# A change to a kernel

A Trainium2 kernel in raw Bass. Each change is traced through the code before it is run; then its result is given, and at the end why.

## The inputs

From the reference program:

~~~python
D_MODEL = 1024
BATCH = 1
SEQ = 1024
DEPTH = 2
DEC_BATCH = 8
DEC_SEQ = 1
PAST_LEN = 2048
PAGE_SIZE = 128
N_MIXERS = 2
HEAD_DIM = 64
RWKV_HEADS = D_MODEL // HEAD_DIM
DECAY_LORA = 64
AAA_LORA = 64
GATE_LORA = 128
N_MIX_VEC = 6
ATT_HEADS = D_MODEL // HEAD_DIM
KV_HEADS = 4
GROUP = ATT_HEADS // KV_HEADS
WINDOW = 128
ATT_BLOCK = 128
ROPE_DIM = HEAD_DIM // 4
ROPE_THETA = 500000.0
D_FF = 4 * D_MODEL
N_RWKV = (DEPTH + N_MIXERS - 1) // N_MIXERS
N_ATTN = DEPTH // N_MIXERS
NORM_EPS = 1e-6
LNX_EPS = 64e-5
N_ADA = 6
kernel_name = 'rwkv7_swa_sink_hybrid_decode_step'
~~~

The reference program's inputs, by name, type and shape:

~~~text
x_prompt: float32 [1, 1024, 1024]
x_sample: float32 [8, 1, 1024]
c_prompt: float32 [1, 1024]
c_sample: float32 [8, 1024]
state_wkv: float32 [1, 8, 16, 64, 64]
state_shift: float32 [1, 8, 1024]
cache_k: float32 [1, 8, 128, 4, 64]
cache_v: float32 [1, 8, 128, 4, 64]
norm1_g: float32 [2, 1024]
norm2_g: float32 [2, 1024]
ada_w: float32 [2, 1024, 6144]
ada_b: float32 [2, 6144]
mlp_up: float32 [2, 1024, 4096]
mlp_down: float32 [2, 4096, 1024]
final_g: float32 [1024]
rw_mix: float32 [1, 6, 1024]
rw_wr: float32 [1, 1024, 1024]
rw_wk: float32 [1, 1024, 1024]
rw_wv: float32 [1, 1024, 1024]
rw_wo: float32 [1, 1024, 1024]
rw_w0: float32 [1, 1024]
rw_w1: float32 [1, 1024, 64]
rw_w2: float32 [1, 64, 1024]
rw_a0: float32 [1, 1024]
rw_a1: float32 [1, 1024, 64]
rw_a2: float32 [1, 64, 1024]
rw_g1: float32 [1, 1024, 128]
rw_g2: float32 [1, 128, 1024]
rw_kk: float32 [1, 1024]
rw_ka: float32 [1, 1024]
rw_rk: float32 [1, 16, 64]
rw_lnx_g: float32 [1, 1024]
rw_lnx_b: float32 [1, 1024]
at_wqkv: float32 [1, 1024, 1536]
at_bqkv: float32 [1, 1536]
at_wo: float32 [1, 1024, 1024]
at_sink: float32 [1, 16]
~~~

## The kernel

This version passes the check below. Parts that the changes do not touch are left out, as marked.

~~~python
from contextlib import ExitStack, contextmanager
import numpy as np
import concourse.bass as bass
from concourse import mybir
F32 = mybir.dt.float32
F32R = mybir.dt.float32r
ALU = mybir.AluOpType
ACT = mybir.ActivationFunctionType
AX = mybir.AxisListType.X
D = 1024
DB = D // 128
SEQ = 1024
DEC = 8
NV = 1 + DEC
# ... lines 15 to 78 left out
    def __init__(self, eng, sem, per=0, i=0, base=0):
        self.eng, self.sem, self.n = eng, sem, 0
# ... lines 81 to 88 left out
        self.sems.append(self.nc.alloc_semaphore(name=name))
# ... lines 90 to 101 left out
def build(nc, io):
    with ExitStack() as root:
# ... lines 104 to 111 left out
        net.gain = sb("gain", [128, 4, DB, NV])
# ... lines 113 to 125 left out
        with ExitStack() as high:
# ... lines 127 to 129 left out
            net.raw = high.enter_context(nc.sbuf_tensor("raw", [128, 2, DB, 128], F32))
            with ExitStack() as first:
                net.raw2 = first.enter_context(nc.sbuf_tensor("raw2", [128, 2, DB, 128], F32))
            net.wL = high.enter_context(nc.sbuf_tensor("wL", [128, 2, DB, 128], F32R))
        net.early = lambda q: [net.shared[:, (3 * q + i) * TT:(3 * q + i + 1) * TT] for i in range(3)]
        with ExitStack() as rwkv:
# ... lines 136 to 138 left out
            with ExitStack() as mixed:
# ... lines 140 to 146 left out
                with ExitStack() as lora:
                    with ExitStack() as first:
                        net.kraw = first.enter_context(nc.sbuf_tensor("kvr_raw", [128, 2, DB, 128], F32))
                        net.kwH, net.kwL = (first.enter_context(nc.sbuf_tensor(f"kvr_w{n}", [128, 2, DB, 128], F32R)) for n in "HL")
                    net.lwH, net.lwL = (lora.enter_context(nc.sbuf_tensor(f"lora_w{n}", [128, 2, DB, LORA], F32R)) for n in "HL")
                    with ExitStack() as first:
                        net.s_lateS = nc.alloc_semaphore(name="late_shift")
                        net.X = first.enter_context(nc.sbuf_tensor("X0", [128, DB, TOK], F32))
# ... lines 155 to 173 left out
        with ExitStack() as plain:
            one = [plain.enter_context(nc.sbuf_tensor(f"one{n}", [128, DB, TOK], F32R)) for n in "HL"]
# ... lines 176 to 188 left out
    at = CONST_AT[name]
# ... lines 190 to 195 left out
        sem = lambda name: net.semaphore(f"{tag}_{name}")
        self.ring = ctx.enter_context(nc.sbuf_tensor(f"{tag}_ring", [128, slots, self.GROUP], F32)) if ring is None else ring
        self.strips = [ctx.enter_context(nc.sbuf_tensor(f"{tag}_strip{i}", [128, 512], F32))[:] for i in range(strips)] if strip is None else [strip]
        self.acc = ctx.enter_context(nc.psum_tensor(f"{tag}_acc", [128, 512], F32)) if acc is None else acc
# ... lines 200 to 233 left out
    at = PARAM_AT["ada_b"] + first
# ... lines 235 to 239 left out
    at = PARAM_AT[("norm1_g", "norm2_g")[slot % 2]] + DB * layer
# ... lines 241 to 243 left out
    at = (layer * N_ADA + part) * DB
    return net.mod[:, at:at + DB, :]
def panel_of(w, m):
    return w[:, bass.ds(m, 128)].rearrange("(k p) m -> p k m", p=128)
# ... lines 248 to 250 left out
        first = [(0, 0), (0, 1), (1, 0), (1, 1), (0, 2), (1, 2)] if g == 0 else [(j, t) for j in range(2) for t in range(NT)]
# ... lines 252 to 259 left out
def stage_tail(net, layer):
    nc, io = net.nc, net.io
    up, down = io["mlp_up"][layer], io["mlp_down"][layer]
    wo = io["rw_wo"][0] if layer == 0 else io["at_wo"][0]
    gates = {"o": mod_part(net, layer, 2), "d": mod_part(net, layer, 5)}
    X, HH, HL, GH, GL, raw, wH, wL = net.X, net.HH, net.HL, net.GH, net.GL, net.raw, net.wH, net.wL
# ... lines 266 to 279 left out
    for u, (kind, p, _) in enumerate(order):
# ... lines 281 to 285 left out
    PROMPT = TT - DEC
# ... lines 287 to 292 left out
    with ExitStack() as ctx:
        def sb(name, shape, dt=F32):
            return ctx.enter_context(nc.sbuf_tensor(f"t{layer}_{name}", shape, dt))
        def sem(name):
            return net.semaphore(f"t{layer}_{name}")
# ... lines 298 to 305 left out
        acc = [bank(f"acc{i}") for i in range(4)]
        spare = [bank(f"spare{i}") for i in range(4)]
# ... lines 308 to 310 left out
        s_high, s_low, s_done, s_add, s_smp = sem("high"), sem("low"), sem("done"), sem("add"), sem("smp")
        s_g, s_gh, s_gl = sem("g"), sem("gh"), sem("gl")
        s_relu = sem("relu")
        s_sq, s_first, s_sum, s_one, s_mean, s_root, s_rs = sem("sq"), sem("first"), sem("sum"), sem("one"), sem("mean"), sem("root"), sem("rs")
        s_xn, s_xs, s_xs2, s_aff, s_nh, s_nl = sem("xn"), sem("xs"), sem("xs2"), sem("aff"), sem("nh"), sem("nl")
# ... lines 316 to 545 left out
        def _(act):
# ... lines 547 to 595 left out
            def affine(q):
# ... lines 597 to 599 left out
                gain, shift = (net.param[:, PARAM_AT[x] + b:PARAM_AT[x] + b + 1] for x in ("rw_lnx_g", "rw_lnx_b"))
# ... lines 601 to 707 left out
        def _(dve):
# ... lines 709 to 784 left out
            def squared(i):
                x = gsq[:, i % 3, :]
                dve.wait_ge(s_relu, i + 1)
                dve.tensor_tensor(x, x, x, ALU.mult).then_inc(s_g, 1)
# ... lines 789 to 893 left out
            else:
                for i in range(5, len(TILES)):
# ... lines 896 to 906 stand in the diff
    return [(j, ps, pairs[r - 1] if r else None) for r, (j, ps) in enumerate(pairs)]
def ranges_of(ps):
    return [(t * TT, (t + 1) * TT) for t in range(NT)] if len(ps) == 2 else [(q * TQ, (q + 1) * TQ) for q in (2 * ps[0], 2 * ps[0] + 1)]
def stage_last(net):
    nc, io = net.nc, net.io
    layer = 1
    up, down, wo = io["mlp_up"][layer], io["mlp_down"][layer], io["at_wo"][0]
    gates = {"o": mod_part(net, layer, 2), "d": mod_part(net, layer, 5)}
    gain, shift = net.gain[:, 2 * layer + 1], mod_part(net, layer, 3)
    X, raw, wH, wL, shared = net.X, net.raw, net.wH, net.wL, net.shared
    rounds = mlp_rounds()
    R = len(rounds)
    jobs = [("o", m, q) for q in range(4) for m in range(DB)]
    weights, ends, mids, mid_bank = [], {}, [], {}
    def add_down(r, pair, ps, wide):
        spans = ranges_of(ps)
        for i in range(4):
            weights.append(("d", r, i))
        units = [(m, s) for s in spans for m in range(DB)] if wide else [(m, s) for m in range(DB) for s in spans]
        for n, (m, s) in enumerate(units):
# ... lines 927 to 932 stand in the diff
            for p in ps:
                ends["p", r, name] = len(jobs)
                jobs.append(("p", r, name, p))
        at = len(jobs)
        if mid:
            add_down(r, *mid, False)
# ... lines 939 to 949 stand in the diff
    job_at = {what: u for u, what in enumerate(jobs)}
# ... lines 951 to 955 left out
    for what in jobs:
        added.append((added[-1] if added else 0) + (what[0] in "od"))
    turn, before, piece_at = {}, {}, {}
    for r, (_, ps, _) in enumerate(rounds):
# ... lines 960 to 984 stand in the diff
        s += k
    step_of = {i: (a, z) for i, a, z in step_at.values()}
    with ExitStack() as ctx:
        def sb(name, shape, dt=F32):
            return ctx.enter_context(nc.sbuf_tensor(f"t1_{name}", shape, dt))
        def sem(name):
            return net.semaphore(f"t1_{name}")
        def bank(name):
            return ctx.enter_context(nc.psum_tensor(f"t1_{name}", [128, 512], F32))
        with ExitStack() as under:
            area32 = [under.enter_context(nc.sbuf_tensor(f"t1_plain{i}", [128, n * TQ], F32)) for i, n in enumerate((56, 56, 20))]
        area = [sb(f"area{i}", [128, n * TQ], F32R) for i, n in enumerate((56, 56, 20))]
# ... lines 997 to 1003 stand in the diff
        tmp = [[shared[:, (4 * p + k) * TQ:(4 * p + k + 1) * TQ] for k in range(4)] for p in range(2)]
        sq, rs, sums = tmp[1][0], tmp[1][1:3], [tmp[0][0], tmp[1][3]]
        def pieces(at, of=area):
            return of[at // 56][:, at % 56 * TQ:(at % 56 + 1) * TQ]
        def combined(p, c, i, low, of=area):
# ... lines 1009 to 1012 left out
        def prepared_place(q, k, low):
            n = 8 * low + k
# ... lines 1015 to 1020 stand in the diff
            return combined(p, c, i, 1, area32)
        G = [area[2][:, 8 * low * TQ:(8 + 8 * low) * TQ].rearrange("p (k t) -> p k t", k=2) for low in range(2)]
        spare_units = area32[2][:, 16 * TQ:16 * TQ + 1024]
# ... lines 1024 to 1029 left out
        def wo_place(m):
            if m < 2:
                return [x[:, m] for x in (wH, wL)]
            at = 8 * TQ + (m - 2) * 2048
            return [area[1][:, at + 1024 * low:at + 1024 * low + 1024].rearrange("p (k m) -> p k m", k=DB) for low in range(2)]
# ... lines 1035 to 1048 stand in the diff
        net.retire()
        block = ctx.enter_context(nc.Block())
# ... lines 1051 to 1058 stand in the diff
            def load_up(r, half, second):
                n = 2 * half + second
                if r:
                    sp.wait_ge(s_low, weight_at["p", r - 1, ("P7", "P3", "P5", "P4")[n]] + 1)
# ... lines 1063 to 1065 left out
            def load_down(r, i):
                pair = rounds[r - 1][0]
                if i == 0:
                    sp.wait_ge(s_low, weight_at["p", r - 1, "P6"] + 1)
                elif i == 1:
                    if r > 1:
                        sp.wait_ge(s_low, weight_at["d", r - 1, 3] + 1)
                else:
# ... lines 1074 to 1086 stand in the diff
            load_x(2)
            load_x(3)
            sp.wait_ge(s_done, 3 * DB)
# ... lines 1090 to 1102 left out
            for i, (at, n) in enumerate(TILES):
                sp.wait_ge(s_fy, 2 * i + 2)
                to = io["out_y_prompt"][0, at:at + n] if n == 128 else io["out_y_sample"].rearrange("b o d -> (b o) d")
# ... lines 1106 to 1109 left out
        def _(pool):
            def low(w):
                pool.wait_ge(s_high, w + 1)
                high, to = slot(w)
                pool.tensor_tensor(to, raw_unit(unit_of(weights[w])), high.bitcast(F32), ALU.subtract).then_inc(s_low, 1)
            def down_low(r, i):
                low(weight_at["d", r, i])
# ... lines 1117 to 1123 stand in the diff
                pool.wait_ge(s_unit[2], 16 * (r + 1))
                pool.tensor_tensor(q11, q11, q21, ALU.subtract).then_inc(s_wsum, 1)
# ... lines 1126 to 1145 left out
        def _(pe):
            def three(out, high, low, h, l, begin, end):
                pe.matmul(out, high, h, start=begin, stop=False, skip_group_check=True)
                pe.matmul(out, high, l, start=False, stop=False, skip_group_check=True)
                return pe.matmul(out, low, h, start=False, stop=end, skip_group_check=True)
            def projection(u):
# ... lines 1152 to 1160 left out
                ins.then_inc(s_done, 1)
            def mean_square(q):
                pe.wait_ge(s_sum, (q + 1) * (DB - 1))
                if q:
                    pe.wait_ge(s_mean, q)
# ... lines 1166 to 1201 stand in the diff
                    ins = three(out[:, 0:TQ], high[:, i, :], low[:, i, :], combined(p, c, i, 0), combined(p, c, i, 1), fresh and i == 0, i == 3)
                ins.then_inc(s_done, 1)
            def hidden(u):
                _, r, m, _, (a, z) = jobs[u]
                w, n = weight_at["d", r, m // 2], mid_bank[u]
                s, ps = r - 1, rounds[r - 1][1]
                pe.wait_ge(s_low, w + 1)
# ... lines 1209 to 1228 stand in the diff
                    to = spare[2 * (i % 2) + h][:].rearrange("p (q c) -> p q c", q=4)
                    for q in range(4):
                        ins = pe.transpose(to[0:n, q, :], X[:, 4 * h + q, at:at + n], ident)
# ... lines 1232 to 1250 left out
                finish(i)
        @block.scalar
# ... lines 1253 to 1260 stand in the diff
                    act.wait_ge(s_done, u + 1)
                    if what[0] == "d":
                        act.wait_ge(s_unit[4 + what[2] % 2], 16 * (2 * (what[1] - 1) + what[2] // 2 + 1))
                    elif what[2] in ("P1", "P2", "P4"):
                        act.wait_ge(s_unit[UNIT[what[2]]], 16 * (what[1] + 1))
                    else:
                        act.wait_ge(s_wsum, 4 * what[1] + ("P7", "P5", "P6", "P3").index(what[2]) + 1)
                    act.activation(slot(w)[0], raw_unit(unit_of(what)), ACT.Copy).then_inc(s_high, 1)
# ... lines 1269 to 1272 left out
            def square(u, m, q):
# ... lines 1274 to 1278 left out
                else:
                    if q * (DB - 1) + m > 1:
                        act.wait_ge(s_sum, q * (DB - 1) + m - 1)
                    act.activation(sq, X[:, m, quarter[q]], ACT.Square).then_inc(s_sq, 1)
            def roots(q):
                act.wait_ge(s_mean, q + 1)
                act.activation(rs[q % 2], rs[q % 2], ACT.Sqrt).then_inc(s_root, 1)
            def normed(q, k):
                b, n = ORDER[k], TQ if q < 3 else PROMPT
                x = plain_place(q, b)[:, 0:n]
                act.wait_ge(s_xn, q * DB + k + 1)
# ... lines 1290 to 1301 stand in the diff
                    act.wait_ge(s_done, 4 * DB)
                act.activation(combined(p, c, i, 0), combined(p, c, i, 1, area32), ACT.Copy).then_inc(s_ch, 1)
            def fill(r, x, n=0):
# ... lines 1305 to 1337 stand in the diff
                if i == 0:
                    act.wait_ge(s_gl, PIECES)
                if i >= 2:
                    act.wait_ge(s_fm, 2 * i - 2)
                for h in range(2):
# ... lines 1343 to 1345 left out
                    act.activation(fsq[0:n], spare[2 * s + h][0:n], ACT.Square, accum_out=ss[0:n, s, h:h + 1]).then_inc(s_fsq, 1)
                act.wait_ge(s_fm, 2 * i + 2)
# ... lines 1348 to 1364 stand in the diff
                if q:
# ... lines 1366 to 1399 stand in the diff
                    _, r, m, _, (a, _) = what
                    refill(u)
# ... lines 1402 to 1411 left out
        def _(dve):
            def add_gated(u, out, gate, m, a, z, smps):
                dve.wait_ge(s_done, u + 1)
                e = min(z, SEQ)
                x = X[:, m, a:e]
                ins = dve.scalar_tensor_tensor(out=x, in0=out[:, 0:e - a], scalar=gate[:, m, 0:1], in1=x, op0=ALU.mult, op1=ALU.add)
                if z <= SEQ:
                    ins.then_inc(s_add, 1)
                    return
                dve.wait_ge(s_add, added[u] - 1)
                dve.tensor_tensor(smp[:], out[:, SEQ - a:z - a], gate[:, m, 1:NV], ALU.mult).then_inc(s_smp, 1)
                dve.wait_ge(s_smp, smps)
                dve.tensor_tensor(X[:, m, SEQ:TOK], X[:, m, SEQ:TOK], smp[:], ALU.add).then_inc(s_add, 1)
# ... lines 1425 to 1431 left out
            def mean(q):
                dve.wait_ge(s_one, q + 1)
                dve.tensor_scalar(rs[q % 2], spare[0][:, 0:TQ], 1.0 / D, EPS, ALU.mult, ALU.add).then_inc(s_mean, 1)
# ... lines 1435 to 1437 left out
            def normalise(q, k):
                b = ORDER[k]
                x = plain_place(q, b)
                dve.wait_ge(s_rs, q + 1)
# ... lines 1442 to 1458 stand in the diff
                    ins = dve.tensor_tensor(t3, b22, t3, ALU.subtract)
                elif j == 2:
                    dve.wait_ge(s_t, n - 1)
                    ins = dve.tensor_tensor(t2, b22, t1, ALU.subtract)
                else:
                    dve.wait_ge(s_t, n)
                    ins = dve.tensor_tensor(t4, b21, t2, ALU.subtract)
                ins.then_inc(s_t, 1)
            def combined_low(n):
                p, c, i = n // 28, n % 28 // 4, n % 4
                high, low = combined(p, c, i, 0), combined(p, c, i, 1)
                dve.wait_ge(s_ch, n + 1)
                dve.wait_ge(s_t, 16 * (p + 1))
                dve.tensor_tensor(low, combined(p, c, i, 1, area32), high.bitcast(F32), ALU.subtract).then_inc(s_cl, 1)
            def prepared_low(q, b):
                dve.wait_ge(s_ph, q * DB + b + 1)
                dve.tensor_tensor(prepared_place(q, b, 1), X[:, b, quarter[q]], prepared_place(q, b, 0).bitcast(F32), ALU.subtract).then_inc(s_pl, 1)
            def fill(r, x, n=0):
# ... lines 1477 to 1514 stand in the diff
                dve.wait_ge(s_fsq, 2 * i + 2)
# ... lines 1516 to 1535 left out
            smps = 0
            for u in range(4 * DB):
# ... lines 1538 to 1552 left out
                if q:
                    for k in SPREAD.get(m, ()):
# ... lines 1555 to 1600 stand in the diff
                        if t == 1 and m in (2, 5):
# ... lines 1602 to 1613 left out
        self.eng, self.sem, self.n = eng, sem, 0
# ... lines 1615 to 1622 left out
def stage_front(net):
    nc, io = net.nc, net.io
    X, hx = net.X, net.hx
    with ExitStack() as ctx:
        def sb(name, shape, dt=F32):
            return ctx.enter_context(nc.sbuf_tensor(f"f_{name}", shape, dt))
        def sem(name):
            return net.semaphore(f"f_{name}")
# ... lines 1631 to 1638 left out
        s_const, s_param, s_c, s_xs, s_shift, s_w = sem("const"), sem("param"), sem("c"), sem("xs"), sem("shift"), sem("w")
# ... lines 1640 to 1644 left out
        s_xn, s_pad0, s_gain, s_smp, s_hA, s_hD, s_hi, s_lo, s_pad = sem("xn"), sem("pad0"), sem("gain"), sem("smp"), sem("hA"), sem("hD"), sem("hi"), sem("lo"), sem("pad")
# ... lines 1646 to 1651 left out
        shift = mod_part(net, 0, 0)
        gain = net.gain[:, 0]
# ... lines 1654 to 1698 left out
        def _(pe):
            def turn(what):
# ... lines 1701 to 1917 left out
        self.net, self.which, self.places = net, which, places
        sem = lambda name: net.semaphore(f"{tag}_{name}")
# ... lines 1920 to 1923 left out
        at = DB * self.which[q // DB] + q % DB
# ... lines 1925 to 1934 left out
        at = PARAM_AT["rw_mix"]
# ... lines 1936 to 1950 left out
        def sem(name):
            return net.semaphore(f"lora_{name}")
# ... lines 1953 to 1957 left out
        acc = ctx.enter_context(nc.psum_tensor("lora_accg", [128, NT, 512], F32))
        ps = ctx.enter_context(nc.psum_tensor("lora_ps", [128, NT, 512], F32))
# ... lines 1960 to 2042 left out
            def second(b):
                pe.wait_ge(s_w2, 64)
                pe.wait_ge(s_in, 2 * NT)
                for n in range(NT):
                    q, t = b * NT + n, slice(n * TT, (n + 1) * TT)
                    if q >= 2:
                        pe.wait_ge(s_ow, q - 1)
                    pe.matmul(bank_w(q), w2[0:64, b * 128:(b + 1) * 128], inner[0:64, t], start=True, stop=True).then_inc(s_pw, 1)
                    if q >= 2:
                        pe.wait_ge(s_oa, q - 1)
                    pe.matmul(bank_a(q), w2[64:128, b * 128:(b + 1) * 128], inner[64:128, t], start=True, stop=True, tile_position=(64, 0)).then_inc(s_pa, 1)
# ... lines 2054 to 2184 left out
        def sem(name):
            return net.semaphore(f"kvr_{name}")
        xm = sb("xm", [128, 3, TOK])
        raw, wH, wL = net.kraw, net.kwH, net.kwL
# ... lines 2189 to 2200 left out
        ZX, tmp, T11 = carve(0, 4160, 2), carve(8320, 480, 2), carve(8320, 32, 128)
# ... lines 2202 to 2207 left out
        acc = ctx.enter_context(nc.psum_tensor("kvr_acc", [128, NT, 512], F32))
        ps = ctx.enter_context(nc.psum_tensor("kvr_ps", [128, NT, 512], F32))
# ... lines 2210 to 2213 left out
        s_high, s_low, s_done, s_free, s_freeR, s_used = sem("high"), sem("low"), sem("done"), sem("free"), sem("freeR"), sem("used")
# ... lines 2215 to 2798 left out
        sem = lambda name: net.semaphore(f"step_{name}")
# ... lines 2800 to 2855 left out
        y, sq, one, two = self.y[:], self.t1[:].rearrange("p r d -> p (r d)")[:, 0:HD], self.sa[:, 0:1], self.sa[:, 1:2]
# ... lines 2857 to 2888 left out
        def sem(name):
            return net.semaphore(f"c_{name}")
# ... lines 2891 to 2901 left out
        sb("first", [128, DB * 4 * C + 2 * DB * HD])
# ... lines 2903 to 2930 left out
        at = lambda h: slice(64 * h, 64 * h + 64)
# ... lines 2932 to 3237 left out
        def sem(name):
            return net.semaphore(f"a_{name}")
        X, HH, HL, raw, wH, wL = net.X, net.HH, net.HL, net.raw, net.wH, net.wL
# ... lines 3241 to 3248 left out
        ST, PTs, R, diag = sb("ST", [128, 128]), sb("PTs", [128, 128]), sb("R", [128, WIN + 1]), sb("diag", [128, 128])
# ... lines 3250 to 3256 left out
        acc = ctx.enter_context(nc.psum_tensor("a_acc", [128, 512], F32))
# ... lines 3258 to 3261 left out
        s_raw, s_high, s_low, s_done, s_q = [sem("raw0"), sem("raw1")], sem("high"), sem("low"), sem("done"), sem("q")
# ... lines 3263 to 3269 left out
        at = PARAM_AT["at_bqkv"]
# ... lines 3271 to 3688 left out
~~~

## The check

Each version is built for the chip and then run in the instruction-level simulator with its race detector on. The run must end, and the outputs must be finite and agree with the reference within bounds. A version can fail by a data race, a semaphore race, a deadlock, NaN or inf, wrong values, a read of memory that it has not written, or a refusal by the build. The simulator fills memory that was never written with NaN and refuses most reads of bytes that still belong to an earlier tile. The race detector takes semaphore waits and drains, with what follows from them, as order. Queue order serves between TensorE's matmuls and transposes, except in the row-tile case below; on another engine it does not order a compute instruction's write after an earlier compute instruction's read, whatever the distance. It also counts as data races, when nothing orders them, two engines on one PSUM bank and 32-partition quadrant, reads included; two matmuls from different row tiles of one tiling mode into one bank and quadrant; and two Pool instructions in which different Q7 cores both read or both write the same 16 partitions, the cores being counted from each operand's start partition. A wait on an engine's compute instruction covers its earlier compute instructions. Most reads of SBUF or PSUM bytes last written under another tensor's name are refused, padding included.

## Change 1, to the kernel above

~~~diff
--- before.py
+++ after.py
@@ -896,11 +896,11 @@
                     tile_mean(i)
                     tile_out(i)
 TQ = TOK // 4
-PROLOGUE = 4
+PROLOGUE = 5
 PAIRS = FF_GROUPS * DB // 2
 FIRST, REST = ("P1", "P2"), ("P6", "P7", "P5", "P4", "P3")
 PRODUCTS = FIRST + REST
-QUADS = ("11", "22", "21", "12")
+BANKS = (0, 2, 1, 3)
 def mlp_rounds():
     half = [[(j, (p,)) for j in range(PROLOGUE)] for p in range(2)]
     pairs = half[0] + half[1] + [(j, (0, 1)) for j in range(PROLOGUE, PAIRS)]
@@ -927,6 +927,21 @@
             mid_bank[len(jobs)] = n
             ends["d", r, m // 2] = len(jobs)
             jobs.append(("d", r, m, pair, s))
+    def rest_of(r):
+        if len(rounds[r][1]) == 1:
+            return [(name, rounds[r][1][0]) for name in REST]
+        if r < R - 1:
+            return [(name, p) for name in REST[:3] for p in range(2)] + [(name, p) for p in range(2) for name in REST[3:]]
+        return [("P6", 0), ("P6", 1), ("P7", 0), ("P5", 0), ("P7", 1), ("P4", 0), ("P3", 0), ("P5", 1), ("P4", 1), ("P3", 1)]
+    def lows_at(r, name, p):
+        ps = rounds[r][1]
+        if name == "P6" and p == ps[0]:
+            return [(x, "11") for x in ps]
+        if len(ps) == 1:
+            return {"P4": [(p, "22")], "P3": [(p, "21"), (p, "12")]}.get(name, [])
+        if r < R - 1:
+            return {("P4", 0): [(0, "22"), (1, "22")], ("P3", 0): [(0, "21")], ("P4", 1): [(0, "12")], ("P3", 1): [(1, "21"), (1, "12")]}.get((name, p), [])
+        return {("P7", 1): [(0, "22")], ("P3", 0): [(0, "21")], ("P5", 1): [(0, "12")], ("P4", 1): [(1, "22")], ("P3", 1): [(1, "21"), (1, "12")]}.get((name, p), [])
     for r, (pair, ps, mid) in enumerate(rounds):
         for name in FIRST:
             weights.append(("p", r, name))
@@ -939,11 +954,9 @@
         mids.append((at, len(jobs)))
         for name in REST:
             weights.append(("p", r, name))
-        for names in [(name,) for name in REST[:3]] + [REST[3:]]:
-            for p in ps:
-                for name in names:
-                    ends["p", r, name] = len(jobs)
-                    jobs.append(("p", r, name, p))
+        for name, p in rest_of(r):
+            ends["p", r, name] = len(jobs)
+            jobs.append(("p", r, name, p))
     mids.append((len(jobs), len(jobs) + NT * DB))
     add_down(R, rounds[-1][0], (0, 1), True)
     weight_at = {what: w for w, what in enumerate(weights)}
@@ -960,25 +973,23 @@
         for p in ps:
             before[r, p] = max((s for s in range(r) if p in rounds[s][1]), default=None)
             turn[r, p] = len(turn)
-        for quad in QUADS[:2]:
-            for p in ps:
-                piece_at[r, p, quad] = len(piece_at)
-        for p in ps:
-            for quad in QUADS[2:]:
-                piece_at[r, p, quad] = len(piece_at)
+        for name, p in rest_of(r):
+            for x, quad in lows_at(r, name, p):
+                piece_at[r, x, quad] = len(piece_at)
     PIECES = len(piece_at)
-    relu_at = {}
-    for (_, _, quad), n in piece_at.items():
-        relu_at[n] = relu_at.get(n - 1, 0) + (quad != "11")
+    HALVES = 2 * PROLOGUE
     quarter = [slice(q * TQ, (q + 1) * TQ) for q in range(4)]
     PROMPT = TQ - DEC
     ORDER = (0, 4, 1, 5, 2, 6, 3, 7)
     SPREAD = {1: (0,), 2: (1, 2), 3: (3,), 4: (4,), 5: (5,), 6: (6,), 7: (7,)}
     SUMS = {(2, 3): (0, 2), (2, 4): (2, 4), (2, 5): (4, 7), (2, 6): (7, 10), (2, 7): (10, 12), (3, 0): (12, 16)}
-    LATER = 8 + 16 + 28
+    LOWS = {(3, m): (2 * m - 2, 2 * m) for m in range(1, DB)}
+    LOWS_FIRST = {"P1": (14, 20), "P2": (20, 24), "P6": (24, 28)}
+    NORM, SUM = 8, 12
+    LATER = SUM + 16 + 28
     fills = []
-    for r in range(PROLOGUE):
-        fills += [(r, "d", n, 1) for n in range(1, 2 * DB, 2) if r] + [(r, x, 0, n) for x, n in (("P6", 2 if r else 0), ("P7", 2), ("P5", 2), ("P3", 3))]
+    for r in range(1, PROLOGUE):
+        fills += [(r, "d", n, 1) for n in range(1, 2 * DB, 2)] + [(r, x, 0, 2) for x in ("P6", "P7", "P5")]
     step_at, s = {}, 0
     for i, (r, x, n, k) in enumerate(fills):
         step_at[r, x, n] = (i, min(s, LATER), min(s + k, LATER))
@@ -997,7 +1008,6 @@
         smp, ss, root = sb("smp", [128, DEC]), sb("ss", [128, 2, 2]), sb("root", [128, 2])
         acc = [bank(f"acc{i}") for i in range(4)]
         spare = [bank(f"spare{i}") for i in range(4)]
-        lead = spare[1:3]
         TILES = [(i * 128, 128) for i in range(SEQ // 128)] + [(SEQ, DEC)]
         ident, ones = c_(net, "ident"), c_(net, "ones")
         fg, fsq = shared[:, 0:D], shared[:, D:D + 512]
@@ -1015,6 +1025,25 @@
             if q % 2 == 0:
                 return pieces(56 + n if n < 8 else 120 + n if n < 12 else 100 + n)
             return pieces(116 + n if n < 12 else 36 + n)
+        def panel_raw(m):
+            if m < 4:
+                return raw[:, m % 2]
+            at = 8 * TQ + (m - 4) * 1024
+            return area32[0][:, at:at + 1024].rearrange("p (k m) -> p k m", k=DB)
+        def samples_place(g):
+            at = 8 * (3, 6)[g] + 4
+            return area32[1][:, at * TQ:(at + 4) * TQ].rearrange("p (b t) -> p b t", b=4)[:, :, PROMPT:TQ]
+        def lead(r, p):
+            return spare[1 + p] if r >= HALVES else spare[1]
+        def second(r, p):
+            return spare[3 * p] if r >= HALVES else spare[2]
+        def bank_of(r, name, p):
+            if r >= HALVES:
+                return p if name in ("P6", "P7", "P4") else 2 + p
+            return {"P6": 0, "P7": 1, "P5": 2, "P4": 3, "P3": 2}[name]
+        def tile_of(r, p, quad):
+            places = {"11": 1, "22": 3, "21": 0, "12": 2} if r >= HALVES else {"11": 1, "22": 0, "21": 3, "12": 2}
+            return tmp[p][places[quad]]
         def plain_place(q, b):
             i, p = b % 4, q // 2
             c = (0, 1)[b // 4] if q % 2 == 0 else (3, 6)[b // 4]
@@ -1035,14 +1064,14 @@
         UNIT = {"P1": 0, "P2": 1, "P6": 4, "P7": 0, "P5": 2, "P4": 3, "P3": 1}
         def unit_of(what):
             return 4 + what[2] % 2 if what[0] == "d" else UNIT[what[2]]
-        s_oraw, s_ohigh, s_olow = [sem("oraw0"), sem("oraw1")], sem("ohigh"), sem("olow")
+        s_oraw, s_ohigh, s_olow = [sem(f"oraw{m}") for m in range(4, DB)], sem("ohigh"), sem("olow")
         s_unit, s_high, s_low, s_wsum = [sem(f"unit{n}") for n in range(6)], sem("high"), sem("low"), sem("wsum")
         s_done, s_add, s_smp, s_x = sem("done"), sem("add"), sem("smp"), [sem(f"x{q}") for q in range(4)]
         s_ph, s_pl = sem("ph"), sem("pl")
         s_sq, s_first, s_sum, s_one, s_mean, s_root, s_rs = sem("sq"), sem("first"), sem("sum"), sem("one"), sem("mean"), sem("root"), sem("rs")
         s_xn, s_xs, s_xs2, s_aff = sem("xn"), sem("xs"), sem("xs2"), sem("aff")
         s_t, s_ch, s_cl = sem("t"), sem("ch"), sem("cl")
-        s_p1, s_r11, s_u2, s_u3, s_c22, s_c21, s_c12 = sem("p1"), sem("r11"), sem("u2"), sem("u3"), sem("c22"), sem("c21"), sem("c12")
+        s_r11, s_u2, s_u3, s_c22, s_c21, s_c12 = sem("r11"), sem("u2"), sem("u3"), sem("c22"), sem("c21"), sem("c12")
         s_relu, s_g, s_gh, s_gl = sem("relu"), sem("g"), sem("gh"), sem("gl")
         s_fg, s_ft, s_fsq, s_fm, s_froot, s_finv, s_fy = sem("fg"), sem("ft"), sem("fsq"), sem("fm"), sem("froot"), sem("finv"), sem("fy")
         s_fout = [sem("fout0"), sem("fout1")]
@@ -1051,8 +1080,7 @@
         @block.sync
         def _(sp):
             def out_panel(m):
-                sp.wait_ge(s_olow, m - 3)
-                sp.dma_start(raw[:, m % 2], panel_of(wo, m * 128)).then_inc(s_oraw[m % 2], 16)
+                sp.dma_start(panel_raw(m), panel_of(wo, m * 128)).then_inc(s_oraw[m - 4], 16)
             def load_x(q):
                 sp.wait_ge(s_pl, (q + 1) * DB)
                 sp.dma_start(X[:, :, quarter[q]], net.x_saved[:, :, quarter[q]]).then_inc(s_x[q], 16)
@@ -1074,13 +1102,11 @@
                     sp.wait_ge(s_low, weight_at["d", r, i - 2] + 1)
                 w = down[2 * pair * 128:(2 * pair + 2) * 128, i * 256:(i + 1) * 256].rearrange("(k p) m -> p k m", p=128)
                 sp.dma_start(raw_unit(4 + i % 2).rearrange("p (k m) -> p k m", k=2), w).then_inc(s_unit[4 + i % 2], 16)
-            out_panel(4)
-            out_panel(5)
+            for m in range(4, DB):
+                out_panel(m)
             load_x(0)
-            out_panel(6)
-            out_panel(7)
             load_x(1)
-            sp.wait_ge(s_olow, 6)
+            sp.wait_ge(s_olow, 2)
             for half in range(2):
                 for second in range(2):
                     load_up(0, half, second)
@@ -1117,7 +1143,7 @@
             for m in range(2, DB):
                 pool.wait_ge(s_ohigh, m - 1)
                 high, to = wo_place(m)
-                pool.tensor_tensor(to, raw[:, m % 2], high.bitcast(F32), ALU.subtract).then_inc(s_olow, 1)
+                pool.tensor_tensor(to, panel_raw(m), high.bitcast(F32), ALU.subtract).then_inc(s_olow, 1)
             q11, q12, q21, q22, extra = (raw_unit(n) for n in range(5))
             for r, (_, _, mid) in enumerate(rounds):
                 low(weight_at["p", r, "P1"])
@@ -1166,36 +1192,40 @@
                 pe.matmul(spare[0][:, 0:TQ], ones, sums[q % 2], start=True, stop=True).then_inc(s_one, 1)
             def bank_free(r, n):
                 at, end = mids[r]
-                busy = [u for u in range(at, end) if mid_bank[u] % 4 == n]
+                busy = [u for u in range(at, end) if BANKS[mid_bank[u] % 4] == n]
                 pe.wait_ge(s_add, added[busy[-1]] if busy else 3 * DB + 5 + n)
             def product(u):
                 _, r, name, p = jobs[u]
                 w, n, c = weight_at["p", r, name], turn[r, p], PRODUCTS.index(name)
+                ps = rounds[r][1]
+                half = r < HALVES
                 pe.wait_ge(s_low, w + 1)
                 if name == "P1":
-                    out = lead[p]
-                    if before[r, p] is not None:
+                    out = lead(r, p)
+                    if r > HALVES:
+                        pe.wait_ge(s_c21, turn[before[r, p], p] + 1)
+                    elif r:
+                        pe.wait_ge(s_u2, turn[r, ps[0]])
+                elif name == "P2":
+                    out = second(r, p)
+                    if r > HALVES:
                         pe.wait_ge(s_r11, turn[before[r, p], p] + 1)
-                elif name == "P2":
-                    out = lead[p]
-                    pe.wait_ge(s_p1, n + 1)
-                elif name == "P6":
-                    out = acc[p]
-                    bank_free(r, p)
-                elif name == "P7":
-                    out = acc[p]
-                    pe.wait_ge(s_u2, n + 1)
-                elif name == "P5":
-                    out = acc[2 + p]
-                    bank_free(r, 2 + p)
-                elif name == "P4":
-                    out = acc[p]
-                    pe.wait_ge(s_u3, n + 1)
+                    elif r:
+                        pe.wait_ge(s_r11, turn[r, ps[0]])
+                    if r == HALVES:
+                        pe.wait_ge(s_mean, 4)
                 else:
-                    out = acc[2 + p]
-                    pe.wait_ge(s_c22, n + 1)
+                    out = acc[bank_of(r, name, p)]
+                    if name in ("P6", "P5") or half and name in ("P7", "P4"):
+                        bank_free(r, bank_of(r, name, p))
+                    elif name == "P7":
+                        pe.wait_ge(s_u2, n + 1)
+                    elif name == "P4":
+                        pe.wait_ge(s_u3, n + 1)
+                    else:
+                        pe.wait_ge(s_c22, n + 1)
                 high, low = (x.rearrange("p (k m) -> p k m", k=4) for x in slot(w))
-                fresh = name in ("P1", "P6", "P5")
+                fresh = name in ("P1", "P2", "P6", "P5") or half and name in ("P7", "P4")
                 for i in range(4):
                     if r in (0, PROLOGUE):
                         pe.wait_ge(s_cl, 28 * p + 4 * c + i + 1)
@@ -1209,20 +1239,19 @@
                 blocks = range(a // TQ, (z - 1) // TQ + 1)
                 pe.wait_ge(s_gl, max(piece_at[s, q // 2, x] for q in blocks for x in (("11", "21"), ("12", "22"))[q % 2]) + 1)
                 if n < 4:
-                    pe.wait_ge(s_c21, turn[s, ps[-1]] + 1)
-                    pe.wait_ge(s_c12, turn[s, ps[-1]] + 1)
+                    pe.wait_ge((s_c21, s_c12)[n % 2], turn[s, ps[0] if n < 2 else ps[-1]] + 1)
                     pe.wait_ge(s_add, added[mids[r][0] - 1])
                 else:
                     pe.wait_ge(s_add, added[u - 4])
                 high, low = (x.rearrange("p (k m) -> p k m", k=2)[:, :, m % 2 * 128:m % 2 * 128 + 128] for x in slot(w))
                 for k in range(2):
-                    ins = three(acc[n % 4][:, 0:z - a], high[:, k, :], low[:, k, :], G[0][:, k, a:z], G[1][:, k, a:z], k == 0, k == 1)
+                    ins = three(acc[BANKS[n % 4]][:, 0:z - a], high[:, k, :], low[:, k, :], G[0][:, k, a:z], G[1][:, k, a:z], k == 0, k == 1)
                 ins.then_inc(s_done, 1)
             def finish(i):
                 at, n = TILES[i]
                 pe.wait_ge(s_add, added[mids[R][0] + ((at + n - 1) // TT + 1) * DB - 1])
                 if i == 0:
-                    pe.wait_ge(s_r11, len(turn))
+                    pe.wait_ge(s_c21, len(turn))
                 if i >= 2:
                     pe.wait_ge(s_fy, 2 * i - 2)
                 for h in range(2):
@@ -1253,8 +1282,8 @@
         def _(act):
             def out_high(m):
                 if m >= 4:
-                    act.wait_ge(s_oraw[m % 2], 16 * ((m - 4) // 2 + 1))
-                act.activation(wo_place(m)[0], raw[:, m % 2], ACT.Copy).then_inc(s_ohigh, 1)
+                    act.wait_ge(s_oraw[m - 4], 16)
+                act.activation(wo_place(m)[0], panel_raw(m), ACT.Copy).then_inc(s_ohigh, 1)
             def refill(u):
                 for w in refill_at.get(u, ()):
                     what = weights[w]
@@ -1290,12 +1319,14 @@
                 act.activation(x, x, ACT.Identity, bias=shift[:, b, 0:1], scale=gain[:, b, 0:1]).then_inc(s_aff, 1)
             def combined_high(n):
                 p, c, i = n // 28, n % 28 // 4, n % 4
+                if n == 0:
+                    act.wait_ge(s_olow, DB - 2)
                 if c < 2:
                     act.wait_ge(s_aff, (2 * p + 1) * DB)
                 elif c == 6:
                     act.wait_ge(s_aff, (2 * p + 2) * DB)
                     if p:
-                        act.wait_ge(s_xs2, DB)
+                        act.wait_ge(s_xs2, 2)
                 else:
                     act.wait_ge(s_t, 16 * p + 4 * i + (3, 2, 1, 4)[c - 2])
                 if p or c == 6:
@@ -1305,33 +1336,21 @@
                 if (r, x, n) in step_at:
                     i, a, z = step_at[r, x, n]
                     for s in range(a, z):
-                        if s < DB:
+                        if s < NORM:
                             normed(3, s)
                     for s in range(*step_of.get(i + 1, (0, 0))):
-                        if s >= 24:
-                            combined_high(28 + s - 24)
+                        if s >= SUM + 16:
+                            combined_high(28 + s - SUM - 16)
+            def squared(r, p, quad):
+                n, x = piece_at[r, p, quad], tile_of(r, p, quad)
+                act.wait_ge({"11": s_r11, "22": s_c22, "21": s_c21, "12": s_c12}[quad], turn[r, p] + 1)
+                act.activation(x, x, ACT.Relu).then_inc(s_relu, 1)
+                act.wait_ge(s_relu, n + 1)
+                act.activation(x, x, ACT.Square).then_inc(s_g, 1)
             def piece_high(r, p, quad):
                 k, q, n = int(quad[0]) - 1, 2 * p + int(quad[1]) - 1, piece_at[r, p, quad]
-                x = tmp[p][{"11": 1, "22": 3, "21": 0, "12": 2}[quad]]
-                if quad == "11":
-                    act.wait_ge(s_r11, turn[r, p] + 1)
-                else:
-                    act.wait_ge({"22": s_c22, "21": s_c21, "12": s_c12}[quad], turn[r, p] + 1)
-                    act.activation(x, x, ACT.Relu).then_inc(s_relu, 1)
-                    act.wait_ge(s_relu, relu_at[n])
-                act.activation(x, x, ACT.Square).then_inc(s_g, 1)
                 act.wait_ge(s_g, n + 1)
-                act.activation(G[0][:, k, quarter[q]], x, ACT.Copy).then_inc(s_gh, 1)
-            def first_copy(u):
-                _, r, _, p = jobs[u]
-                act.wait_ge(s_done, u + 1)
-                if before[r, p] is not None:
-                    act.wait_ge(s_gl, piece_at[before[r, p], p, "21"] + 1)
-                act.activation(tmp[p][0], lead[p][:, 0:TQ], ACT.Copy).then_inc(s_p1, 1)
-            def first_relu(u):
-                _, r, _, p = jobs[u]
-                act.wait_ge(s_done, u + 1)
-                act.activation(tmp[p][1], lead[p][:, 0:TQ], ACT.Relu).then_inc(s_r11, 1)
+                act.activation(G[0][:, k, quarter[q]], tile_of(r, p, quad), ACT.Copy).then_inc(s_gh, 1)
             def tile(i):
                 at, n = TILES[i]
                 s = i % 2
@@ -1348,17 +1367,14 @@
                 act.activation(root[0:n, s:s + 1], root[0:n, s:s + 1], ACT.Sqrt).then_inc(s_froot, 1)
             for b in range(DB):
                 prepare(0, b)
-            out_high(2)
-            out_high(3)
+            for m in range(2, DB):
+                out_high(m)
             for u in range(4 * DB):
                 _, m, q = jobs[u]
                 if q < 3:
                     prepare(q + 1, m)
-                if q == 0 and m < 4:
-                    out_high(4 + m)
-                if q == 3:
-                    for n in range(3 * m, 3 * m + 3):
-                        combined_high(n)
+                for n in range(*LOWS.get((q, m), (0, 0))):
+                    combined_high(n)
                 square(u, m, q)
                 if q and m == 0:
                     roots(q - 1)
@@ -1366,34 +1382,30 @@
                     for k in SPREAD.get(m, ()):
                         normed(q - 1, k)
                 refill(u)
-            for n in range(24, 28):
-                combined_high(n)
             for u in range(4 * DB, len(jobs)):
                 what = jobs[u]
                 if what[0] == "p":
                     _, r, name, p = what
                     ps = rounds[r][1]
-                    if name == "P1":
-                        first_copy(u)
-                        if r and p == ps[0]:
-                            piece_high(r - 1, rounds[r - 1][1][-1], "12")
-                    if name == "P2":
-                        first_relu(u)
-                    if name == "P6" and p == ps[-1]:
+                    if r == 0:
+                        for n in range(*LOWS_FIRST.get(name, (0, 0))):
+                            combined_high(n)
+                    if name == "P6" and p == ps[0]:
                         at, end = mids[r]
                         act.wait_ge(s_done, end if end > at else 4 * DB)
                         for x in ps:
                             piece_high(r, x, "11")
                         if r == 0:
                             roots(3)
-                    if name == "P5" and p == ps[-1]:
-                        for x in ps:
-                            piece_high(r, x, "22")
-                    if name == "P4":
-                        piece_high(r, p, "21")
-                    if name == "P3" and (p != ps[-1] or r == R - 1):
-                        piece_high(r, p, "12")
-                    refill(u)
+                    if name != "P3":
+                        refill(u)
+                    quad = {"P2": "11", "P5": "22", "P4": "21", "P3": "12"}.get(name)
+                    if quad:
+                        squared(r, p, quad)
+                    if quad and quad != "11":
+                        piece_high(r, p, quad)
+                    if name == "P3":
+                        refill(u)
                     if p == ps[-1]:
                         fill(r, name)
                 else:
@@ -1442,17 +1454,22 @@
                 if q >= 2:
                     dve.wait_ge(s_done, (q + 1) * DB)
                 dve.tensor_tensor(x, X[:, b, quarter[q]], rs[q % 2], ALU.mult).then_inc(s_xn, 1)
-                if q == 3:
-                    dve.wait_ge(s_xn, q * DB + k + 1)
-                    dve.tensor_tensor(x[:, PROMPT:TQ], x[:, PROMPT:TQ], gain[:, b, 1:NV], ALU.mult).then_inc(s_xs, 1)
-                    dve.wait_ge(s_xs, k + 1)
-                    dve.tensor_tensor(x[:, PROMPT:TQ], x[:, PROMPT:TQ], shift[:, b, 1:NV], ALU.add).then_inc(s_xs2, 1)
+            def samples_gain(g):
+                dve.wait_ge(s_xn, 4 * DB)
+                x = samples_place(g)
+                dve.tensor_tensor(x, x, gain[:, 4 * g:4 * g + 4, 1:NV], ALU.mult).then_inc(s_xs, 1)
+            def samples_shift(g):
+                dve.wait_ge(s_xs, g + 1)
+                x = samples_place(g)
+                dve.tensor_tensor(x, x, shift[:, 4 * g:4 * g + 4, 1:NV], ALU.add).then_inc(s_xs2, 1)
             def token_sum(n):
                 p, i, j = n // 16, n % 16 // 4, n % 4
                 b11, b21, t2, t3, t1, t4, b22 = (combined(p, c, i, 1, area32) for c in range(7))
                 dve.wait_ge(s_aff, (2 * p + 1) * DB + 2 * i + 2)
+                if n == 0:
+                    dve.wait_ge(s_olow, DB - 2)
                 if p:
-                    dve.wait_ge(s_xs2, 2 * i + 2)
+                    dve.wait_ge(s_xs2, 2)
                 if j == 0:
                     ins = dve.tensor_tensor(t1, t3, b11, ALU.subtract)
                 elif j == 1:
@@ -1477,38 +1494,42 @@
                 if (r, x, n) in step_at:
                     _, a, z = step_at[r, x, n]
                     for s in range(a, z):
-                        if s < DB:
+                        if s < NORM:
                             normalise(3, s)
-                        elif s < 24:
-                            token_sum(16 + s - DB)
+                        elif s < NORM + 2:
+                            samples_gain(s - NORM)
+                        elif s < SUM:
+                            samples_shift(s - NORM - 2)
+                        elif s < SUM + 16:
+                            token_sum(16 + s - SUM)
                         else:
-                            combined_low(28 + s - 24)
+                            combined_low(28 + s - SUM - 16)
             def piece_low(r, p, quad):
                 k, q = int(quad[0]) - 1, 2 * p + int(quad[1]) - 1
                 dve.wait_ge(s_gh, piece_at[r, p, quad] + 1)
-                dve.tensor_tensor(G[1][:, k, quarter[q]], tmp[p][{"11": 1, "22": 3, "21": 0, "12": 2}[quad]], G[0][:, k, quarter[q]].bitcast(F32), ALU.subtract).then_inc(s_gl, 1)
-            def after_p6(u):
-                _, r, _, p = jobs[u]
+                dve.tensor_tensor(G[1][:, k, quarter[q]], tile_of(r, p, quad), G[0][:, k, quarter[q]].bitcast(F32), ALU.subtract).then_inc(s_gl, 1)
+            def after(u):
+                _, r, name, p = jobs[u]
+                n, t, half = turn[r, p], tmp[p], r < HALVES
+                first = lead(r, p)[:, 0:TQ]
                 dve.wait_ge(s_done, u + 1)
-                dve.wait_ge(s_p1, turn[r, p] + 1)
-                dve.tensor_tensor(tmp[p][2], acc[p][:, 0:TQ], tmp[p][0], ALU.add).then_inc(s_u2, 1)
-            def after_p7(u):
-                _, r, _, p = jobs[u]
-                dve.wait_ge(s_done, u + 1)
-                dve.tensor_tensor(tmp[p][3], acc[p][:, 0:TQ], tmp[p][0], ALU.add).then_inc(s_u3, 1)
-            def after_p5(u):
-                _, r, _, p = jobs[u]
-                dve.wait_ge(s_done, u + 1)
-                dve.wait_ge(s_u3, turn[r, p] + 1)
-                dve.tensor_tensor(tmp[p][3], acc[2 + p][:, 0:TQ], tmp[p][3], ALU.add).then_inc(s_c22, 1)
-            def after_p4(u):
-                _, r, _, p = jobs[u]
-                dve.wait_ge(s_done, u + 1)
-                dve.tensor_tensor(tmp[p][0], acc[p][:, 0:TQ], tmp[p][0], ALU.add).then_inc(s_c21, 1)
-            def after_p3(u):
-                _, r, _, p = jobs[u]
-                dve.wait_ge(s_done, u + 1)
-                dve.tensor_tensor(tmp[p][2], acc[2 + p][:, 0:TQ], tmp[p][2], ALU.add).then_inc(s_c12, 1)
+                if name == "P2":
+                    dve.tensor_tensor(t[1], second(r, p)[:, 0:TQ], first, ALU.add).then_inc(s_r11, 1)
+                    return
+                new = acc[bank_of(r, name, p)][:, 0:TQ]
+                if name == "P6":
+                    dve.tensor_tensor(t[2], new, first, ALU.add).then_inc(s_u2, 1)
+                elif name == "P7":
+                    if half:
+                        dve.wait_ge(s_u2, n + 1)
+                    dve.tensor_tensor(t[3], new, t[2] if half else first, ALU.add).then_inc(s_u3, 1)
+                elif name == "P5":
+                    dve.wait_ge(s_u3, n + 1)
+                    dve.tensor_tensor(t[0] if half else t[3], new, t[3], ALU.add).then_inc(s_c22, 1)
+                elif name == "P4":
+                    dve.tensor_tensor(t[3] if half else t[0], new, t[3] if half else first, ALU.add).then_inc(s_c21, 1)
+                elif name == "P3":
+                    dve.tensor_tensor(t[2], new, t[2], ALU.add).then_inc(s_c12, 1)
             def tile_mean(i):
                 s, n = i % 2, TILES[i][1]
                 m = root[0:n, s:s + 1]
@@ -1555,46 +1576,35 @@
                         normalise(q - 1, k)
                 for n in range(*SUMS.get((q, m), (0, 0))):
                     token_sum(n)
-                if q == 3:
-                    for n in range(3 * m, 3 * m + 3):
-                        combined_low(n)
+                for n in range(*LOWS.get((q, m), (0, 0))):
+                    combined_low(n)
             add_square(3, DB - 1)
-            for n in range(24, 28):
-                combined_low(n)
             for u in range(4 * DB, len(jobs)):
                 what = jobs[u]
                 if what[0] == "p":
                     _, r, name, p = what
                     ps = rounds[r][1]
                     if name == "P6":
-                        after_p6(u)
-                        if r == 0:
+                        for x, quad in lows_at(r, name, p):
+                            piece_low(r, x, quad)
+                    if name != "P1":
+                        after(u)
+                    if r == 0:
+                        for n in range(*LOWS_FIRST.get(name, (0, 0))):
+                            combined_low(n)
+                        if name == "P6":
                             mean(3)
-                    if name == "P7":
-                        if p == ps[0]:
-                            for x in ps:
-                                piece_low(r, x, "11")
-                        after_p7(u)
-                        if r == 0:
+                        if name == "P5":
                             inverse(3)
-                    if name == "P5":
-                        after_p5(u)
-                        if p == ps[-1]:
-                            for x in ps:
-                                piece_low(r, x, "22")
-                    if name == "P4":
-                        after_p4(u)
-                    if name == "P3":
-                        piece_low(r, p, "21")
-                        after_p3(u)
+                    if name != "P6":
+                        for x, quad in lows_at(r, name, p):
+                            piece_low(r, x, quad)
                     if p == ps[-1]:
                         fill(r, name)
-                    if name == "P3":
-                        piece_low(r, p, "12")
                 else:
                     _, r, m, _, (a, z) = what
                     smps += z > SEQ
-                    add_gated(u, acc[mid_bank[u] % 4], gates["d"], m, a, z, smps)
+                    add_gated(u, acc[BANKS[mid_bank[u] % 4]], gates["d"], m, a, z, smps)
                     fill(r, "d", mid_bank[u])
                     if r == R:
                         t = a // TT
~~~

### Trace

1. Hunks in order.
 - `PROLOGUE` goes from 4 to 5; `QUADS` goes, `BANKS=(0,2,1,3)` arrives.
 - `rest_of` and `lows_at` give the product order and the low-half order; `piece_at` follows them.
 - `relu_at` goes; `HALVES=10`, `LOWS`, `LOWS_FIRST`, `NORM=8`, `SUM=12`, `LATER=56` and a new `fills` arrive.
 - `panel_raw` puts wo panels 4..7 in area32[0] with four `s_oraw` semaphores; `samples_place` views area32[1].
 - `lead`, `second`, `bank_of`, `tile_of` remap PSUM banks and the `tmp` tiles; `s_p1` goes.
 - SP loads the panels with no wait; Pool reads `panel_raw`.
 - PE `product`, `hidden`, `finish` get new waits.
 - ACT drops the copy of P1; `squared` is split from `piece_high`.
 - DVE gets `samples_gain`, `samples_shift` and one `after(u)`; `piece_low` and the combined lows move.

2. Panels. 8*TQ = 2064, so panels 4..7 cover elements 2064..6160 of 14448 in area32[0]. DMA writes and ACT/Pool read under the same name. `for m in range(2, DB): out_high(m)` waits `s_oraw[m - 4]` at 16, one DMA per semaphore. Would plain data overwrite a panel still being read? Token sums and combined highs wait `s_olow` at DB-2 = 6, which is all six Pool reads, and each Pool read follows ACT's `s_ohigh`. `normalise(0, k)` runs in q=1, after DVE has waited for the eight q=0 projections; their weight waits are in left-out lines. SP's `wait_ge(s_olow, 2)` covers panels 2 and 3, the only ones left in `raw`.

3. Fill counts. Rounds 1..4 each give 8 single "d" steps plus 2+2+2, so 14, and 4*14 = 56 = `LATER`. Steps 0..7 normalise, 8..9 are gain, 10..11 shift, 12..27 sums, 28..55 lows. `samples_gain` waits `s_xn` at 32, and both operands have shape [128, 4, 8]. All 56 end at P5 of round 4, before round 5 needs `28 * p`. The round-0 lows run 0..13 in q=3, then 14..19, 20..23, 24..27. P1 needs 4, P2 8, P6 12, P7 16, P5 20, P4 24, P3 28, each issued by then.

4. Piece order. Half round: lows 11, 22, 21, 12; ACT produces 11 (P2), 22 (P5), 21 (P4), 12 (P3). Middle full round: 11, 11, 22, 22, 21/0, 12/0, 21/1, 12/1 on both sides. Last round: 11, 11, 22/0, 21/0, 12/0, 22/1, 21/1, 12/1 on both sides. Semaphore numbers therefore agree.

5. Could DVE and ACT wait on each other? At P6, DVE's `piece_low` 11 needs ACT's `piece_high`, which waits only for the mid jobs and `s_g`. At P4, DVE does `after` first and then low 22, which ACT made at P5. In the last round low 22/0 comes after P7/1, and ACT has passed P5/0. No cycle appears in the printed lines. Weight ends in the last round stay in weight order; the refill map itself is left out.

6. PSUM banks. Half: P1 in spare[1], P2 in spare[2], P6 in acc[0], P7 in acc[1], P5 then P3 in acc[2], P4 in acc[3]. `hidden` with n = 0..3 uses banks 0, 2, 1, 3 and waits c21, c12, c21, c12. A DVE semaphore covers earlier DVE work, so u2, c12, u3, c21 are all covered. In full rounds those waits match p=0, 0, 1, 1. At r=10, P1 waits `s_u2` at 10, the last half-round reader of spare[1]; that wait also covers the r11 reads of spare[2]. P2's spare[0] has `s_mean` at 4. For r>10, c21 is the last reader of `lead`.

7. `tmp` tiles across rounds. t[1] is rewritten at P2 of r+1. PE's P1 there waits for u2 (or c21) of the round before, which follows the low of 11 on DVE. t[2] and t[3] are rewritten after `bank_free` waits on mid `s_add`, later on DVE than every low of the previous round. These close.

8. `tmp` tiles within a half round, p=0, r=1, following DVE:
 - P6 writes t[2] and increments `s_u2`.
 - P7 waits `s_u2`, reads t[2], writes t[3], increments `s_u3`.
 - P5 waits `s_u3`; `t[0] if half else t[3]` is t[0], so it reads t[3] and writes t[0], incrementing `s_c22`.
 - P4 is `dve.tensor_tensor(t[3] if half else t[0], new, t[3] if half else first, ALU.add)`: it reads and overwrites t[3].
 So the P4 instruction writes t[3], which the P5 instruction before it on DVE reads. What makes P5 finish reading first?

9. Test the waits. P4's only DVE wait is `dve.wait_ge(s_done, u + 1)`. In a half round PE's P4 takes `half and name in ("P7", "P4")`, which calls `bank_free(r, 3)`: an `s_add` value from the mid jobs (in round 0 from the projections), before P6. The `elif` waits on `s_u3` and `s_c22` are not reached. PE's `s_low` wait is for P4's weight; ACT's weight copies waiting on `s_done` and loads never wait on `s_c22`. ACT's first `s_c22` wait is in `squared` 22, after P5's refill, and DVE hears of it only in `piece_low` 22, which comes after `after(u)` of P4. So `s_done` for P4 can be reached before c22 completes.

10. Could something between P5 and P4 on DVE supply the order? Half-round `lows_at` gives nothing for P5. Round 0 adds `inverse(3)`, whose root ACT issued at P6. Rounds 1..4 add fills that wait on sums or earlier ACT steps; rounds 5..9 add nothing. Queue order alone does not order a DVE write after an earlier DVE read under the check. P3's write of t[2] differs: PE's P3 waits `s_c22`, which covers P7's read.

11. Full rounds: P5 works in place on t[3] and P4 writes t[0], so the gap belongs to the ten half rounds.

12. Forecast: no earlier build refusal or cycle shows. The write of t[3] by P4 against the read of t[3] by P5 is unordered on every half round, the first being round 0, so the race detector may report a data race in SBUF. Values would probably be right, since the additions follow each other in the queue.

Verdict before the run: it fails with a data race (chance of passing: 6 in 100).

### Result

The version was refused by the build.

~~~text
AssertionError: tensor_tensor: in0 and in1 cannot both be in PSUM; an instruction reads at most one non-scalar input from PSUM (copy one to SBUF first)
  line 185, in build: stage_last(net)
  line 1423, in stage_last: @block.vector
  line 1591, in _: after(u)
  line 1517, in after: dve.tensor_tensor(t[1], second(r, p)[:, 0:TQ], first, ALU.add).then_inc(s_r11, 1)
~~~

## Trying a fix

The message names the P2 addition in `after(u)`: `in0` is `second(r, p)`, a `spare` bank, and `in1` is `first`, the view of `lead(r, p)`, also a `spare` bank. The PSUM page of the Trainium skill gives the same limit of one tensor input from PSUM. The setting-off line is `first = lead(r, p)[:, 0:TQ]`, once ACT's copy of P1 went. The same slip stands in P6, and in P7 and P4 of full rounds, where `new` is an `acc` bank. A repair can put P1 in SBUF for all of them: `t[0]` is free from the previous round's low of 22 (half) or 21 (full) until P5 or P4 overwrites it. The race that trace steps 8 and 9 forecast, half-round P4 writing `t[3]` after P5 reads it, gets a wait on `s_c22` as well.

~~~diff
--- before.py
+++ after.py
@@ -1072,5 +1072,5 @@
         s_xn, s_xs, s_xs2, s_aff = sem("xn"), sem("xs"), sem("xs2"), sem("aff")
         s_t, s_ch, s_cl = sem("t"), sem("ch"), sem("cl")
-        s_r11, s_u2, s_u3, s_c22, s_c21, s_c12 = sem("r11"), sem("u2"), sem("u3"), sem("c22"), sem("c21"), sem("c12")
+        s_p1, s_r11, s_u2, s_u3, s_c22, s_c21, s_c12 = sem("p1"), sem("r11"), sem("u2"), sem("u3"), sem("c22"), sem("c21"), sem("c12")
         s_relu, s_g, s_gh, s_gl = sem("relu"), sem("g"), sem("gh"), sem("gl")
         s_fg, s_ft, s_fsq, s_fm, s_froot, s_finv, s_fy = sem("fg"), sem("ft"), sem("fsq"), sem("fm"), sem("froot"), sem("finv"), sem("fy")
@@ -1342,4 +1342,11 @@
                         if s >= SUM + 16:
                             combined_high(28 + s - SUM - 16)
+            def first_copy(u):
+                _, r, _, p = jobs[u]
+                s = before[r, p]
+                act.wait_ge(s_done, u + 1)
+                if s is not None:
+                    act.wait_ge(s_gl, piece_at[s, p, "22" if s < HALVES else "21"] + 1)
+                act.activation(tmp[p][0], lead(r, p)[:, 0:TQ], ACT.Copy).then_inc(s_p1, 1)
             def squared(r, p, quad):
                 n, x = piece_at[r, p, quad], tile_of(r, p, quad)
@@ -1391,4 +1398,6 @@
                         for n in range(*LOWS_FIRST.get(name, (0, 0))):
                             combined_high(n)
+                    if name == "P1":
+                        first_copy(u)
                     if name == "P6" and p == ps[0]:
                         at, end = mids[r]
@@ -1512,7 +1521,8 @@
                 _, r, name, p = jobs[u]
                 n, t, half = turn[r, p], tmp[p], r < HALVES
-                first = lead(r, p)[:, 0:TQ]
+                first = t[0]
                 dve.wait_ge(s_done, u + 1)
                 if name == "P2":
+                    dve.wait_ge(s_p1, n + 1)
                     dve.tensor_tensor(t[1], second(r, p)[:, 0:TQ], first, ALU.add).then_inc(s_r11, 1)
                     return
@@ -1528,4 +1538,6 @@
                     dve.tensor_tensor(t[0] if half else t[3], new, t[3], ALU.add).then_inc(s_c22, 1)
                 elif name == "P4":
+                    if half:
+                        dve.wait_ge(s_c22, n + 1)
                     dve.tensor_tensor(t[3] if half else t[0], new, t[3] if half else first, ALU.add).then_inc(s_c21, 1)
                 elif name == "P3":
~~~

Each DVE addition now has one PSUM input. ACT's write of `t[0]` waits for its last low; DVE waits `s_p1`, so the existing `s_u2` and `s_c21` waits cover ACT's read of `lead` too. Half-round P5 overwrites `t[0]` only after `s_u3`, past P6's read. The wait on `s_c22` closes the `t[3]` gap. Risks are one more semaphore and faults in moved fills, panels or left-out refills, which the early refusal hid. Chance of passing: 77 in 100.

The patched version passed the check.

The run confirms that the patched version builds and passes the check; it was not run on a chip. The patch cures the refusal. It gives up the change's removal of ACT's copy of P1. PE's P1 still waits for `s_u2` or `s_c21`, so the bank is held longer than the copy needs. At r=10 the `s_u2` wait also covers P2's read of `spare[2]` before P1 of p=1 writes that bank. The `s_c22` wait is not proven necessary.

## Why change 1 failed

The rule is the builder's, and the Trainium skill's PSUM page has it too: VectorE takes at most one tensor input from PSUM, and a second is read as zeros. Before change 1, P1 and P2 accumulated in one bank, and `first_copy` put P1 into `tmp[p][0]` for the later additions.

The forecast race has its own rule: a DVE write is not ordered after an earlier DVE read by the queue. Before change 1, P5 worked in place on `tmp[p][3]` and P4 wrote `tmp[p][0]`.

On a chip. The build refuses this version, so no program exists and nothing reaches a chip.

The trace in hindsight. Step 6 left the gap. It lists "P1 in spare[1], P2 in spare[2], P6 in acc[0]" and checks bank reuse and waits, but never asks which memory each `tensor_tensor` input lives in. Step 1 noted "ACT drops the copy of P1", and the copy's purpose was not followed. Step 12's "no earlier build refusal" is false and rested on that omission.

Steps 8 to 12 forecast a race of P4's write of `t[3]` with P5's read. The verdict named the wrong failure: the build refused the version before the race detector could run. Whether the race is there is not settled by the printed runs: the patched version adds the wait on `s_c22`, and the weight slots and the refill table are left out. Step 10 missed one edge. In round 2 the fill at P5 runs `token_sum(30)` and `token_sum(31)` on DVE between P5 and P4. The latter waits `s_t` at 31, an increment made by `token_sum(30)`, which follows P5's addition, so P5's read has finished before P4's write. Steps 11 and 12 are therefore too wide in giving the gap to all ten half rounds. In the other nine the printed lines show no ordering edge.

To carry over. When a change drops a copy from PSUM to SBUF and lets VectorE read the bank directly, name the memory of both tensor inputs of every instruction that used the copy: at most one may be in PSUM.
